# Pre-norm statistic of x: one replicating ones matmul and a full-width root and reciprocal, with the norm semaphores renumbered

A Trainium2 kernel in raw Bass, reviewed for correctness before it was run.

## The reference

~~~python
import math
import numpy as np
import jax
import jax.numpy as jnp
from jax import lax
D_MODEL = 1024
BATCH = 1
SEQ = 256
DEPTH = 2
DEC_BATCH = 1
DEC_SEQ = 64
PAST_LEN = 256
CHUNK = 64
Q_BLOCK = 128
EPS = 1e-6
NEG_INF = -1e30
H_A = 4
DK_A = 32
DV_A = 64
GLA_RANK = 16
GLA_TAU = 16.0
H_D = 4
DK_D = 64
DV_D = 128
H_R = 4
DK_R = 64
DV_R = 64
ROPE_BASE = 10000.0
D_FF = 2816
W_GLA = H_A * DV_A
W_DIFF = H_D * DV_D
W_RET = H_R * DV_R
D_MIX = W_GLA + W_DIFF + W_RET
IN_SPLITS = (GLA_RANK, H_A * DK_A, H_A * DK_A, W_GLA, W_GLA,
             2 * H_D * DK_D, 2 * H_D * DK_D, W_DIFF,
             H_R * DK_R, H_R * DK_R, W_RET, W_RET)
D_IN = 3344
kernel_name = 'hymba_gla_diff_retention_macaron_step'
def _rms_norm(x, g):
    xf = x.astype(jnp.float32)
    y = xf * lax.rsqrt(jnp.mean(xf * xf, axis=-1, keepdims=True) + EPS)
    return (y * g.astype(jnp.float32)).astype(x.dtype)
def _layer_norm(x, g):
    xf = x.astype(jnp.float32)
    xc = xf - jnp.mean(xf, axis=-1, keepdims=True)
    y = xc * lax.rsqrt(jnp.mean(xc * xc, axis=-1, keepdims=True) + EPS)
    return (y * g.astype(jnp.float32)).astype(x.dtype)
def _swiglu(h, w_up, w_down):
    gate, up = jnp.split(h @ w_up, 2, axis=-1)
    return (jax.nn.silu(gate) * up) @ w_down
def _to_chunks(x, c):
    b, t, h, d = x.shape
    return x.reshape(b, t // c, c, h, d).transpose(1, 0, 3, 2, 4)
def _from_chunks(o):
    n, b, h, c, d = o.shape
    return o.transpose(1, 0, 3, 2, 4).reshape(b, n * c, h, d)
def _rotary(x, pos):
    half = x.shape[-1] // 2
    inv = ROPE_BASE ** (-jnp.arange(half, dtype=jnp.float32) / half)
    ang = pos.astype(jnp.float32)[:, None] * inv[None, :]
    cos = jnp.cos(ang)[None, :, None, :]
    sin = jnp.sin(ang)[None, :, None, :]
    xf = x.astype(jnp.float32)
    x1, x2 = xf[..., :half], xf[..., half:]
    return jnp.concatenate([x1 * cos - x2 * sin, x1 * sin + x2 * cos], axis=-1).astype(x.dtype)
def _gla_chunked(q, k, v, log_a, s0):
    t = q.shape[1]
    c = min(CHUNK, t)
    tri = jnp.tril(jnp.ones((c, c), dtype=bool))
    def step(s, inp):
        qc, kc, vc, ac = inp
        b = jnp.cumsum(ac, axis=2)
        rel = jnp.where(tri[:, :, None], b[:, :, :, None, :] - b[:, :, None, :, :], -jnp.inf)
        scores = jnp.einsum('bhtsd,bhsd->bhts', qc[:, :, :, None, :] * jnp.exp(rel), kc)
        o = jnp.einsum('bhts,bhsv->bhtv', scores, vc) + jnp.einsum('bhtd,bhdv->bhtv', qc * jnp.exp(b), s)
        b_last = b[:, :, -1]
        s_new = jnp.exp(b_last)[..., None] * s + jnp.einsum(
            'bhsd,bhsv->bhdv', kc * jnp.exp(b_last[:, :, None, :] - b), vc)
        return s_new, o
    xs = tuple(_to_chunks(a.astype(jnp.float32), c) for a in (q, k, v, log_a))
    s_fin, o = lax.scan(step, s0.astype(jnp.float32), xs)
    return _from_chunks(o), s_fin.astype(s0.dtype)
def _retention_chunked(q, k, v, s0):
    t = q.shape[1]
    c = min(CHUNK, t)
    lg = jnp.log(1.0 - 2.0 ** (-5.0 - jnp.arange(H_R, dtype=jnp.float32)))
    idx = jnp.arange(c, dtype=jnp.float32)
    tri = idx[:, None] >= idx[None, :]
    dec = jnp.exp(jnp.where(tri[None], (idx[:, None] - idx[None, :])[None] * lg[:, None, None], -jnp.inf))
    q_dec = jnp.exp((idx[None, :] + 1.0) * lg[:, None])
    k_dec = jnp.exp((c - 1.0 - idx[None, :]) * lg[:, None])
    c_dec = jnp.exp(c * lg)
    def step(s, inp):
        qc, kc, vc = inp
        scores = jnp.einsum('bhtd,bhsd->bhts', qc, kc) * dec[None]
        o = jnp.einsum('bhts,bhsv->bhtv', scores, vc) + jnp.einsum(
            'bhtd,bhdv->bhtv', qc * q_dec[None, :, :, None], s)
        s_new = c_dec[None, :, None, None] * s + jnp.einsum(
            'bhsd,bhsv->bhdv', kc * k_dec[None, :, :, None], vc)
        return s_new, o
    xs = tuple(_to_chunks(a.astype(jnp.float32), c) for a in (q, k, v))
    s_fin, o = lax.scan(step, s0.astype(jnp.float32), xs)
    return _from_chunks(o), s_fin.astype(s0.dtype)
def _diff_attention(q, k, v, q_pos, k_pos, lam):
    b, tq = q.shape[0], q.shape[1]
    qb = min(Q_BLOCK, tq)
    nb = tq // qb
    kf = k.astype(jnp.float32) * DK_D ** -0.5
    vf = v.astype(jnp.float32)
    slopes = 2.0 ** (-8.0 * jnp.arange(1, H_D + 1, dtype=jnp.float32) / H_D)
    k_chunk = k_pos // CHUNK
    q_blocks = q.astype(jnp.float32).reshape(b, nb, qb, H_D, 2, DK_D).swapaxes(0, 1)
    p_blocks = q_pos.reshape(nb, qb)
    def one_block(args):
        qblk, pblk = args
        s = jnp.einsum('bqhmd,bkhmd->bmhqk', qblk, kf)
        dist = jnp.abs(pblk[:, None] - k_pos[None, :]).astype(jnp.float32)
        visible = k_chunk[None, :] <= (pblk // CHUNK)[:, None]
        s = jnp.where(visible, s - slopes[:, None, None] * dist, NEG_INF)
        p = jax.nn.softmax(s, axis=-1)
        a = p[:, 0] - lam * p[:, 1]
        return jnp.einsum('bhqk,bkhv->bqhv', a, vf)
    o = lax.map(one_block, (q_blocks, p_blocks))
    return o.swapaxes(0, 1).reshape(b, tq, H_D, DV_D)
def _mixer(h, l, P, past_k, past_v, s_gla0, s_ret0):
    b, t, _ = h.shape
    past_len = 0 if past_k is None else past_k.shape[1]
    pos = past_len + jnp.arange(t)
    z = h @ P['w_in'][l]
    offs = [int(o) for o in np.cumsum(IN_SPLITS)[:-1]]
    a_lr, gq, gk, gv, gr, dq, dk, dv, rq, rk, rv, rg = jnp.split(z, offs, axis=-1)
    q_a = gq.reshape(b, t, H_A, DK_A) * DK_A ** -0.5
    k_a = gk.reshape(b, t, H_A, DK_A)
    v_a = gv.reshape(b, t, H_A, DV_A)
    log_a = jax.nn.log_sigmoid((a_lr @ P['w_gla_a2'][l] + P['b_gla_a'][l]).astype(jnp.float32)) / GLA_TAU
    o_a, s_gla = _gla_chunked(q_a, k_a, v_a, log_a.reshape(b, t, H_A, DK_A), s_gla0)
    o_a = _rms_norm(o_a.astype(h.dtype), P['gla_norm'][l]).reshape(b, t, W_GLA) * jax.nn.silu(gr)
    q_d = dq.reshape(b, t, H_D, 2, DK_D)
    k_rows = dk.reshape(b, t, H_D, 2 * DK_D)
    v_rows = dv.reshape(b, t, H_D, DV_D)
    if past_k is None:
        k_all, v_all = k_rows, v_rows
    else:
        k_all = jnp.concatenate([past_k.astype(k_rows.dtype), k_rows], axis=1)
        v_all = jnp.concatenate([past_v.astype(v_rows.dtype), v_rows], axis=1)
    lam_p = P['diff_lambda'][l].astype(jnp.float32)
    lam_init = 0.8 - 0.6 * math.exp(-0.3 * l)
    lam = jnp.exp(jnp.sum(lam_p[0] * lam_p[1])) - jnp.exp(jnp.sum(lam_p[2] * lam_p[3])) + lam_init
    o_d = _diff_attention(q_d, k_all.reshape(b, past_len + t, H_D, 2, DK_D), v_all,
                          pos, jnp.arange(past_len + t), lam)
    o_d = (_rms_norm(o_d.astype(h.dtype), P['diff_subln'][l]) * (1.0 - lam_init)).reshape(b, t, W_DIFF)
    q_r = _rotary(rq.reshape(b, t, H_R, DK_R), pos)
    k_r = _rotary(rk.reshape(b, t, H_R, DK_R), pos) * DK_R ** -0.5
    v_r = rv.reshape(b, t, H_R, DV_R)
    o_r, s_ret = _retention_chunked(q_r, k_r, v_r, s_ret0)
    o_r = _layer_norm(o_r.astype(h.dtype), P['ret_norm'][l]).reshape(b, t, W_RET) * jax.nn.silu(rg)
    out = jnp.concatenate([o_a, o_d, o_r], axis=-1) @ P['w_out'][l]
    return out, k_rows, v_rows, s_gla, s_ret
def _layer(x, l, P, past_k, past_v, s_gla0, s_ret0):
    h = _rms_norm(x, P['ffn1_norm_pre'][l])
    x = x + 0.5 * _rms_norm(_swiglu(h, P['ffn1_w_up'][l], P['ffn1_w_down'][l]), P['ffn1_norm_post'][l])
    h = _rms_norm(x, P['mix_norm_pre'][l])
    m, k_rows, v_rows, s_gla, s_ret = _mixer(h, l, P, past_k, past_v, s_gla0, s_ret0)
    x = x + _rms_norm(m, P['mix_norm_post'][l])
    h = _rms_norm(x, P['ffn2_norm_pre'][l])
    x = x + 0.5 * _rms_norm(_swiglu(h, P['ffn2_w_up'][l], P['ffn2_w_down'][l]), P['ffn2_norm_post'][l])
    return x, k_rows, v_rows, s_gla, s_ret
def setup_inputs(seed: int = 0) -> dict:
    key = jax.random.key(seed)
    ks = jax.random.split(key, 24)
    f32 = jnp.float32
    def nrm(k, shape, scale):
        return jax.random.normal(k, shape, f32) * scale
    def gain(k, shape):
        return 1.0 + 0.05 * jax.random.normal(k, shape, f32)
    return {
        'x_prompt': nrm(ks[0], (BATCH, SEQ, D_MODEL), 1.0),
        'x_sample': nrm(ks[1], (DEC_BATCH, DEC_SEQ, D_MODEL), 1.0),
        'cache_diff_k': nrm(ks[2], (DEPTH, DEC_BATCH, PAST_LEN, H_D, 2 * DK_D), 1.0),
        'cache_diff_v': nrm(ks[3], (DEPTH, DEC_BATCH, PAST_LEN, H_D, DV_D), 1.0),
        'state_gla': nrm(ks[4], (DEPTH, DEC_BATCH, H_A, DK_A, DV_A), 1.0),
        'state_ret': nrm(ks[5], (DEPTH, DEC_BATCH, H_R, DK_R, DV_R), 1.0),
        'ffn1_norm_pre': gain(ks[6], (DEPTH, D_MODEL)),
        'ffn1_w_up': nrm(ks[7], (DEPTH, D_MODEL, 2 * D_FF), D_MODEL ** -0.5),
        'ffn1_w_down': nrm(ks[8], (DEPTH, D_FF, D_MODEL), D_FF ** -0.5),
        'ffn1_norm_post': gain(ks[9], (DEPTH, D_MODEL)),
        'mix_norm_pre': gain(ks[10], (DEPTH, D_MODEL)),
        'w_in': nrm(ks[11], (DEPTH, D_MODEL, D_IN), D_MODEL ** -0.5),
        'w_gla_a2': nrm(ks[12], (DEPTH, GLA_RANK, H_A * DK_A), GLA_RANK ** -0.5),
        'b_gla_a': nrm(ks[13], (DEPTH, H_A * DK_A), 0.1),
        'gla_norm': gain(ks[14], (DEPTH, H_A, DV_A)),
        'diff_lambda': nrm(ks[15], (DEPTH, 4, DK_D), 0.1),
        'diff_subln': gain(ks[16], (DEPTH, DV_D)),
        'ret_norm': gain(ks[17], (DEPTH, H_R, DV_R)),
        'w_out': nrm(ks[18], (DEPTH, D_MIX, D_MODEL), D_MIX ** -0.5),
        'mix_norm_post': gain(ks[19], (DEPTH, D_MODEL)),
        'ffn2_norm_pre': gain(ks[20], (DEPTH, D_MODEL)),
        'ffn2_w_up': nrm(ks[21], (DEPTH, D_MODEL, 2 * D_FF), D_MODEL ** -0.5),
        'ffn2_w_down': nrm(ks[22], (DEPTH, D_FF, D_MODEL), D_FF ** -0.5),
        'ffn2_norm_post': gain(ks[23], (DEPTH, D_MODEL)),
    }
def reference(x_prompt, x_sample, cache_diff_k, cache_diff_v, state_gla, state_ret,
              ffn1_norm_pre, ffn1_w_up, ffn1_w_down, ffn1_norm_post,
              mix_norm_pre, w_in, w_gla_a2, b_gla_a, gla_norm, diff_lambda, diff_subln,
              ret_norm, w_out, mix_norm_post,
              ffn2_norm_pre, ffn2_w_up, ffn2_w_down, ffn2_norm_post):
    P = {
        'ffn1_norm_pre': ffn1_norm_pre, 'ffn1_w_up': ffn1_w_up, 'ffn1_w_down': ffn1_w_down,
        'ffn1_norm_post': ffn1_norm_post, 'mix_norm_pre': mix_norm_pre, 'w_in': w_in,
        'w_gla_a2': w_gla_a2, 'b_gla_a': b_gla_a, 'gla_norm': gla_norm, 'diff_lambda': diff_lambda,
        'diff_subln': diff_subln, 'ret_norm': ret_norm, 'w_out': w_out, 'mix_norm_post': mix_norm_post,
        'ffn2_norm_pre': ffn2_norm_pre, 'ffn2_w_up': ffn2_w_up, 'ffn2_w_down': ffn2_w_down,
        'ffn2_norm_post': ffn2_norm_post,
    }
    bp = x_prompt.shape[0]
    xp, xs = x_prompt, x_sample
    kp, vp, gp, rp = [], [], [], []
    ksm, vsm, gsm, rsm = [], [], [], []
    for l in range(DEPTH):
        xp, k_, v_, g_, r_ = _layer(xp, l, P, None, None,
                                    jnp.zeros((bp, H_A, DK_A, DV_A), x_prompt.dtype),
                                    jnp.zeros((bp, H_R, DK_R, DV_R), x_prompt.dtype))
        kp.append(k_); vp.append(v_); gp.append(g_); rp.append(r_)
        xs, k_, v_, g_, r_ = _layer(xs, l, P, cache_diff_k[l], cache_diff_v[l], state_gla[l], state_ret[l])
        ksm.append(k_); vsm.append(v_); gsm.append(g_); rsm.append(r_)
    new_k_prompt = jnp.stack(kp)
    new_v_prompt = jnp.stack(vp)
    state_gla_prompt = jnp.stack(gp)
    state_ret_prompt = jnp.stack(rp)
    new_k_sample = jnp.stack(ksm)
    new_v_sample = jnp.stack(vsm)
    state_gla_sample = jnp.stack(gsm)
    state_ret_sample = jnp.stack(rsm)
    return (xp, xs, new_k_prompt, new_v_prompt, state_gla_prompt, state_ret_prompt,
            new_k_sample, new_v_sample, state_gla_sample, state_ret_sample)
_drawn_inputs = setup_inputs
def setup_inputs(seed=0):
    import zlib
    import numpy as np
    out = dict(_drawn_inputs(seed))
    spreads = {}
    factors = {'diff_lambda': 3.473}
    for name, (base, spread) in spreads.items():
        noise = np.random.default_rng([zlib.crc32(name.encode()), seed]).standard_normal(out[name].shape)
        drawn = base * np.exp(spread * noise) if base else spread * noise
        out[name] = jnp.asarray(drawn.astype(out[name].dtype))
    for name, factor in factors.items():
        out[name] = (out[name] * factor).astype(out[name].dtype)
    return out
~~~

## The kernel before

This version passed the check below.

Parts that the change does not touch are left out, as marked.

~~~python
from contextlib import ExitStack
import numpy as np
import concourse.bass as bass
from concourse import mybir
F32 = mybir.dt.float32
F32R = mybir.dt.float32r
U8 = mybir.dt.uint8
ACT = mybir.ActivationFunctionType
ALU = mybir.AluOpType
AX = mybir.AxisListType
P = 128
DEPTH, D, D_FF, D_IN = 2, 1024, 2816, 3344
T_P, T_S, PAST = 256, 64, 256
T = T_P + T_S
KD = D // P
KF = D_FF // P
TOK = (0, 128, 192)
EPS = 1e-6
RANK, H, DK_A, DV_A, DK_D, DV_D, DK_R, DV_R = 16, 4, 32, 64, 64, 128, 64, 64
C_BIAS, C_GLA, C_ATT, C_RET, C_LAM, C_ATT1, C_MAPS = 0, 1, 3, 4, 6, 7, 8
PARAMS = 6 * KD + 9
ROW_B = 6 * 2 * KD
ROW_GLA, ROW_ATT, ROW_RET = ROW_B + 2, ROW_B + 6, ROW_B + 8
ROWS = ROW_B + 12
THIRD = ((0, 8), (8, 15), (15, 22))
N_UP, N_DOWN, N_MIX, N_OUT = 2 * KF, 3 * KD, 27, KD
U_F1, U_MIX = 0, N_UP + N_DOWN
U_OUT = U_MIX + N_MIX
U_F2 = U_OUT + N_OUT
UNITS = U_F2 + N_UP + N_DOWN
SLOTS = 6
X_IN_BANK = (4, 5, 7)
X_BANK, Y_BANK = (0, 1, 4, 5, 7, 6), (0, 1, 4, 5, 7, 2)
G_F1, G_MIX = 0, KF + KD
G_OUT = G_MIX + N_MIX
G_F2 = G_OUT + N_OUT
GROUPS = G_F2 + KF + KD
GQ, GK, GV, RQ, RK, RV, GR, RG = 0, 1, 2, 4, 6, 8, 22, 24
DQ, DKK, DV = (10, 13, 16, 19), (11, 14, 17, 20), (12, 15, 18, 21)
NZ = 26
W_IN_TILE = (0, 1, 2, 3, 18, 19, 20, 21, 22, 23, 6, 10, 14, 7, 11, 15, 8, 12, 16, 9, 13, 17, 4, 5, 24, 25)
ROW_AT = {0: (0, 2), 1: (2, 2), 6: (4, 2), 7: (6, 2), 2: (8, 1), 3: (9, 1)}
HEAD_ORDER = (2, 3, 4, 5, 0, 1, 6, 7)
STAT_OF = {"b": 4, "c": 5}
STAT_BANK = {"b": 4, "c": 6}
LEVELS = (128, 64, 32, 16, 8, 4, 2, 1, 0)
SPLITS = DKK + DV + (GV, GV + 1, RV, RV + 1)
ATT = [(h, b) for h in range(H) for b in range(3)]
KEYS = (1, 2, 3)
BIAS_AT = (0, 128, 384)
OPENING = 4
PIECES = 8
G_BANK = tuple(v if v < OPENING + 2 else (v - OPENING - 2) % 3 for v in range(N_MIX))
G_PRIOR = tuple(max([w for w in range(v) if G_BANK[w] == G_BANK[v]], default=None) for v in range(N_MIX))
# ... lines 55 to 58 left out
SCHEDULE = (
# ... lines 60 to 156 left out
MILESTONES = milestones()
READER = {"tok": ("act", "tok"), "rot": ("dve", "rot"), "ret_kt": ("act", "ret_kt"), "ketok": ("act", "ketok"), "ret_s": ("dve", "ret_s"),
          "ret_state": ("dve", "ret_state"), "ret_o": ("dve", "ret_o"), "ret_mu": ("dve", "ret_xc")}
SHARED = [(kind, "" if not arg else arg[0]) for kind, *arg in SCHEDULE if kind in READER and (kind, *arg) not in (("rot", 0), ("rot", 1))]
ROT_BANK = (6, 7, 3, 3)
def constants():
# ... lines 163 to 171 left out
    add("lam", np.tile(np.concatenate([lam, 1.0 - lam])[None, :], (P, 1)))
# ... lines 173 to 219 left out
def build(nc, ins, outs, table_at):
    ctx = ExitStack()
    with ctx:
        def sb(name, shape, dt=F32):
            return ctx.enter_context(nc.sbuf_tensor(name, shape, dt))
        def sem(name):
            return ctx.enter_context(nc.semaphore(name))
# ... lines 227 to 232 left out
        NCONST = sum(n for _, n in table_at.values())
        FIRST = table_at["rot"][0]
        N_PAR = 16 * 10
# ... lines 236 to 313 left out
        ps = ctx.enter_context(nc.psum_tensor("ps", [P, 8, 512], F32))
        ps_g, ps_m = ps[:, 0:4, :], ps[:, 4:8, :]
        ps_stat, ps_rs = ps[:, 6, :], ps[:, 7, :]
        x_out = const[:, table_at["cos"][0]:table_at["cos"][0] + 3 * D].rearrange("p (i c) -> p i c", i=3)
        def half(i, hf):
            return i, slice(hf * 512, hf * 512 + 512)
        def slot(l, u):
# ... lines 321 to 328 left out
        masks_loaded = sem("masks_loaded")
        par_mm = sem("par_mm")
        raw_in = [sem(f"raw_in{s}") for s in range(SLOTS)]
        w_hi, w_lo, w_used = sem("w_hi"), sem("w_lo"), sem("w_used")
        evac = sem("evac")
        x_new = sem("x_new")
        y_norm = sem("y_norm")
        xn_hi, xn_lo = sem("xn_hi"), sem("xn_lo")
        sq_x = sem("sq_x")
        x_sum_lo, x_sum_hi = sem("sum_of_first_squares"), sem("sum_of_last_squares")
        x_add = sem("x_add")
        ss_mm = sem("ss_mm")
        ss_sqrt = sem("ss_sqrt")
        inv_out = sem("inv_out")
        rs_mm = sem("rs_mm")
        up_mul, silu, prod = sem("gate_scaled"), sem("silu_done"), sem("hidden_product")
        hid_hi, hid_lo = sem("hid_hi"), sem("hid_lo")
        y_sq = sem("y_sq")
        y_acc = sem("y_acc")
# ... lines 348 to 371 left out
        def _(sp):
# ... lines 373 to 391 left out
            sp.dma_start(x_in[:, 0:2, :], ins["x_prompt"][0].rearrange("(i p) c -> p i c", p=P)).then_inc(x_loaded, 16)
            sp.dma_start(x_in[0:64, 2, :], ins["x_prompt"][0, TOK[2]:T_P, :]).then_inc(x_loaded, 16)
            sp.dma_start(x_in[64:128, 2, :], ins["x_sample"][0]).then_inc(x_loaded, 16)
            for l in range(DEPTH):
# ... lines 396 to 432 left out
        def _(pool):
# ... lines 434 to 437 left out
            def sum_x(l, n):
                for k in range(5, KD):
# ... lines 440 to 442 left out
                    i = pool.tensor_tensor(ssum_x[:, :], y[:, 4, :] if k == 5 else ssum_x[:, :], y[:, k, :], ALU.add)
                    i.then_inc(x_add if k < KD - 1 else x_sum_hi, 1)
            def dist(l, n):
                c = LEVELS[n]
# ... lines 447 to 464 left out
            for l in range(DEPTH):
                sum_x(l, 0)
                if l == 0:
# ... lines 468 to 473 left out
                    pool.dma_start(mask[:, :, :].rearrange("p a b -> p (a b)"), ins["masks"]).then_inc(masks_loaded, 16)
                pool.wait_ge(w_used, SLOTS + l * UNITS + U_MIX)
                then_pass(pool)
                pool.dma_start(kc_raw, ins["cache_diff_k"][bass.ds(l, 1), 0].rearrange("a (i p) h d -> p (a i) (h d)", p=P)
# ... lines 478 to 526 left out
            for hf in range(2):
                r, c = half(2, hf)
                pool.wait_ge(y_scaled, hf + 1)
                pool.tensor_tensor(x_out[:, r, c], x_out[:, r, c], x_in[:, r, c], ALU.add).then_inc(y_last, 1)
# ... lines 531 to 533 left out
        def _(pe):
            pe.sem_inc(w_used, SLOTS)
            def product(out, s, blk, xh, xl, first, last):
                w = slice(blk * P, blk * P + P)
                pe.matmul(out, w_h[s][:, w], xl, start=first, stop=False)
                pe.matmul(out, w_l[s][:, w], xh, start=False, stop=False)
                return pe.matmul(out, w_h[s][:, w], xh, start=False, stop=last)
            def tile_part(s, bank, k0, k1, order=range(KD), xh=xn_h, xl=xn_l):
                for i in range(k0, k1):
                    k = order[i]
                    mm = product(ps[:, bank, 0:T], s, k, xh[:, k, :], xl[:, k, :], i == 0, i == KD - 1)
                if k1 == KD:
                    mm.then_inc(w_used, 1)
            def opening_step(l, u0, n, i, order=range(KD), xh=xn_h, xl=xn_l):
                pe.wait_ge(xn_lo, (l * 4 + n) * KD + i + 1)
                for t in range(OPENING):
                    if i == 0:
                        pe.wait_ge(w_lo, l * UNITS + u0 + t + 1)
                    tile_part(slot(l, u0 + t), t, i, i + 1, order, xh, xl)
            def opening(l, u0, n, norm, m):
                for i in range(KD):
                    opening_step(l, u0, n, i)
                    if i == KD - 2:
                        stat_x(l, norm, m)
                spread(l, norm)
            def stat_x(l, n, m):
                pe.wait_ge(x_sum_lo, l * 3 + m + 1)
                for i in range(3):
                    pe.matmul(ps_stat[:, i:i + 1], ssum[:, TOK[i]:TOK[i] + P], C("ones")[:, 0:1], start=i == 0, stop=False,
                              skip_group_check=True)
                pe.wait_ge(x_sum_hi, l * 3 + m + 1)
                for i in range(3):
                    mm = pe.matmul(ps_stat[:, i:i + 1], ssum_x[:, TOK[i]:TOK[i] + P], C("ones")[:, 0:1], start=False, stop=True,
                                   skip_group_check=True)
                mm.then_inc(ss_mm, 1)
            def stat_y(l, n, m):
                pe.wait_ge(y_acc, (l * 3 + m + 1) * (KD - 1) + 2)
                for i in range(3):
                    pe.matmul(ps_stat[:, i:i + 1], ssum[:, TOK[i]:TOK[i] + P], C("ones")[:, 0:1], start=i == 0, stop=False,
                              skip_group_check=True)
                pe.wait_ge(y_sq, (l * 3 + m + 1) * KD)
                for i in range(3):
                    mm = pe.matmul(ps_stat[:, i:i + 1], sq[1][:, TOK[i]:TOK[i] + P], C("ones")[:, 0:1], start=False, stop=True,
                                   skip_group_check=True)
                mm.then_inc(ss_mm, 1)
            def spread(l, n):
                pe.wait_ge(inv_out, l * 6 + n + 1)
                for i in range(3):
                    mm = pe.matmul(ps_rs[:, TOK[i]:TOK[i] + P], inv[:, i:i + 1].broadcast_to([P, P]), C("ident"),
                                   start=True, stop=True)
                mm.then_inc(rs_mm, 1)
            def keep_busy(n):
                for _ in range(n):
                    pe.matmul(ps_stat[:, 128:384], C("ident"), const[:, 0:256], start=True, stop=True, skip_group_check=True)
            def ffn(l, u0, g0, norm, n, m):
                def up_pair(i, q, free):
                    pe.wait_ge(w_lo, 6 * i + (l * UNITS + u0 + 2 * q + 2))
                    if free:
                        pe.wait_ge(evac, 3 * i + (l * GROUPS + g0 + q - 2))
                    for g in range(2):
                        tile_part(slot(l, u0 + 2 * q + g), 2 * q + g, 0, KD)
                opening(l, u0, n, norm, m)
                up_pair(0, 2, False)
                with pe.Fori(1, KF // 3) as i:
                    for q in range(3):
                        up_pair(i, q, True)
                up_pair(KF // 3, 0, True)
                def down_pair(i):
                    for b in range(2):
                        pe.wait_ge(evac, 2 * i + (l * GROUPS + g0 + KF + b - 1))
                        for t, (a, z_) in enumerate(THIRD):
# ... lines 605 to 608 left out
                                mm = product(ps[:, 2 + b, 0:T], slot(l, u), k - a, hid_h[:, k, :], hid_l[:, k, :], k == 0, k == KF - 1)
                            mm.then_inc(w_used, 1)
                with pe.Fori(0, KD // 2 - 1) as i:
                    down_pair(i)
                last = l == DEPTH - 1 and norm == 4
                if last:
                    pe.wait_ge(evac, l * GROUPS + g0 + KF)
                    turned(x, X_BANK, 0, KD, x_turn)
                down_pair(KD // 2 - 1)
                stat_y(l, norm + 1, norm // 2)
                if last:
                    pe.wait_ge(evac, l * GROUPS + g0 + KF + KD - 1)
                    pe.wait_ge(x_turned, 6)
                    turned(y, Y_BANK, 0, KD - 1, y_turn)
                    pe.wait_ge(evac, l * GROUPS + g0 + KF + KD)
                    turned(y, Y_BANK, KD - 1, KD, y_turn)
                else:
                    spread(l, norm + 1)
                    keep_busy(6)
            def turned(t, banks, k0, k1, done):
                for k in range(k0, k1):
                    for i in range(3):
                        mm = pe.transpose(ps[:, banks[2 * i + k // 4], (k % 4) * P:(k % 4) * P + P], t[:, k, TOK[i]:TOK[i] + P],
                                          C("ident"))
                    if k % 4 == 3:
                        mm.then_inc(done, 1)
            pe.wait_ge(x_loaded, 4 * 16)
            for k in range(KD):
                if k >= 3:
                    pe.wait_ge(x_new, k - 2)
                for i in range(3):
                    mm = pe.transpose(ps[:, X_IN_BANK[k % 3], TOK[i]:TOK[i] + P], x_in[:, i, k * P:(k + 1) * P], C("ident"))
                mm.then_inc(x_mm, 1)
                if k == 1:
# ... lines 643 to 646 left out
            def heads_out(bank, j, sc, v_tok, s0, q0):
# ... lines 648 to 651 left out
                for h in pair:
                    pe.matmul(out(h)[:, 0:256], v(h, 0), s(h)[:, 256:512], start=True, stop=False, skip_group_check=True)
                for h in pair:
                    pe.matmul(out(h)[:, 128:256], v(h, 1), s(h)[:, 0:128], start=False, stop=False, skip_group_check=True)
                for h in pair:
                    pe.matmul(out(h)[:, 256:320], v(h, 2), s(h)[:, 192:256], start=False, stop=False, skip_group_check=True)
                for h in pair:
                    mm = pe.matmul(out(h)[:, 256:320], s0(h), q0(h), start=False, stop=True, skip_group_check=True)
                return mm
            def shared_free(l, kind, n=""):
# ... lines 662 to 667 left out
            def mixer_step(l, kind, n):
# ... lines 669 to 812 left out
                elif kind == "stat":
# ... lines 814 to 822 left out
                    else:
                        for i in range(3):
                            mm = pe.matmul(ps[:, STAT_BANK[n], T + i:T + i + 1], z[:, STAT_OF[n], TOK[i]:TOK[i] + P], C("head128"), start=True, stop=True,
                                           skip_group_check=True)
                    mark("pe", mm, f"ms_{n}")
                elif kind == "spread":
                    j = HEAD_ORDER.index(n)
                    after(pe, l, "dve", {4: "inv_b", 5: "inv_c"}.get(n, "inv_a"))
# ... lines 831 to 834 left out
                    else:
                        for i in range(3):
                            mm = pe.matmul(ps[:, bank, TOK[i]:TOK[i] + P], inv_h[:, n - 4, i:i + 1].broadcast_to([P, P]), C("ident"),
                                           start=True, stop=True)
                    mark("pe", mm, f"spread{n}")
                elif kind == "out":
                    if n == 0:
                        pe.wait_ge(evac, l * GROUPS + G_MIX + N_MIX)
                        after(pe, l, "act", "sqrt_a")
                    opening_step(l, U_OUT, 2, n, HEAD_ORDER, xw_h, xw_l)
            for l in range(DEPTH):
                ffn(l, U_F1, G_F1, 0, 0, 0)
                opening(l, U_MIX, 1, 2, 1)
                pe.wait_ge(tables_loaded, PIECES * 16)
                pe.wait_ge(pick_loaded, 16)
                for kind, *arg in SCHEDULE:
                    if kind == "part":
                        v, k0, k1 = arg
                        if k0 == 0:
                            pe.wait_ge(w_lo, l * UNITS + U_MIX + v + 1)
                            if G_PRIOR[v] is not None:
                                pe.wait_ge(evac, l * GROUPS + G_MIX + G_PRIOR[v] + 1)
                        tile_part(slot(l, U_MIX + v), G_BANK[v], k0, k1)
                    else:
                        mixer_step(l, kind, arg[0] if arg else None)
                for v in range(OPENING, N_OUT):
                    pe.wait_ge(w_lo, l * UNITS + U_OUT + v + 1)
                    if v >= 6:
                        pe.wait_ge(evac, l * GROUPS + G_OUT + v - 5)
                    tile_part(slot(l, U_OUT + v), v % 6, 0, KD, HEAD_ORDER, xw_h, xw_l)
                stat_y(l, 3, 1)
                spread(l, 3)
                keep_busy(6)
                ffn(l, U_F2, G_F2, 4, 3, 2)
        @block.scalar
        def _(act):
            act.dma_start(const[:, 0:FIRST], ins["tables"][:, 0:FIRST]).then_inc(x_loaded, 16)
            norms = ("ffn1_norm_pre", "ffn1_norm_post", "mix_norm_pre", "mix_norm_post", "ffn2_norm_pre", "ffn2_norm_post")
            for n, name in enumerate(norms):
                r = n * DEPTH * KD
                act.dma_start(par_in[r:r + DEPTH * KD, :], ins[name].rearrange("l (k p) -> (l k) p", p=P)).then_inc(par_loaded, 16)
# ... lines 876 to 882 left out
            act.dma_start(lam_in[:, :, :, :].rearrange("p l a b -> p (l a b)"),
                          ins["diff_lambda"].rearrange("(o l) a b -> o (l a b)", o=1).broadcast_to([P, DEPTH * 4 * DK_D])
                          ).then_inc(lam_loaded, 16)
            def tile(t, k):
                return t[:, k, :] if isinstance(k, int) else t[:, bass.ds(k, 1), :].rearrange("p a t -> p (a t)")
            def split_hi(l, n, k, src, gain):
                scale = 1.0 if gain is None else gains[l][:, gain, k:k + 1]
                dst = xw_h if gain is None else xn_h
                act.activation(dst[:, k, :], src[:, k, :], ACT.Copy, scale=scale).then_inc(xn_hi, 1)
            def root(l, n, half=False):
                act.wait_ge(ss_mm, l * 6 + n + 1)
                act.activation(var[:, 0:3], ps_stat[:, 0:3], ACT.Sqrt, scale=(4.0 if half else 1.0) / D).then_inc(ss_sqrt, 1)
            def pre(l, n, norm, m, u0):
                def square(k):
                    act.activation(y[:, k, :], x[:, k, :], ACT.Square).then_inc(sq_x, 1)
                for k in range(KD):
                    act.wait_ge(x_new, (l * 3 + m) * KD + k + 1)
                    split_hi(l, n, k, x, norm)
                    if l == 0 and n == 0 and k < 2:
                        hi(act, l, u0 + k + 2)
                    if k:
                        square(k - 1)
                square(KD - 1)
                for v in (4, 5):
                    hi(act, l, u0 + v)
                act.preload_act_table(ACT.Sqrt)
                root(l, norm)
            def y_tile(l, m, i, phase, bank, b, gain, used):
                act.wait_ge(w_used, used)
                act.wait_ge(y_acc, l * 3 * (KD - 1) + (m + (phase * (KD - 1) + 1)))
                act.activation(sq[b][:, :], ps[:, bank, 0:T], ACT.Square).then_inc(y_sq, 1)
                scale = gains[l][:, gain, m:m + 1] if i is None else gains[l][:, gain, bass.ds(m, 1)]
                act.activation(tile(y, m), ps[:, bank, 0:T], ACT.Copy, scale=scale).then_inc(evac, 1)
            def ffn(l, u0, norm, n):
                f, phase = norm // 4, norm // 2
                pre(l, n, norm, phase, u0)
                act.preload_act_table(ACT.Silu)
                def up_step(i, q, ahead, late):
# ... lines 921 to 944 left out
                with act.Fori(0, KD // 2 - 1) as i:
                    for b in range(2):
                        for t in range(2):
                            hi(act, l, d0 + 3 * b + t + 5, i)
                        y_tile(l, 2 * i + b, i, phase, 2 + b, b, norm + 1, 6 * i + (SLOTS + l * UNITS + d0 + 3 * b + 3))
                        hi(act, l, d0 + 3 * b + 7, i)
                m = KD - 2
                last = l == DEPTH - 1 and f == 1
                if last:
                    for hf in range(2):
                        act.wait_ge(x_turn, hf + 1)
                        for i in range(3):
                            r, c = half(i, hf)
                            act.activation(x_out[:, r, c], ps[:, X_BANK[2 * i + hf], :], ACT.Copy).then_inc(x_turned, 1)
                for t in range(2):
                    hi(act, l, d0 + 3 * m + t + 5)
                y_tile(l, m, None, phase, 2, 0, norm + 1, SLOTS + l * UNITS + d0 + 3 * m + 3)
                for t in range(3):
                    hi(act, l, d0 + 3 * m + t + 7)
                act.preload_act_table(ACT.Sqrt)
                y_tile(l, m + 1, None, phase, 3, 1, norm + 1, SLOTS + l * UNITS + d0 + 3 * m + 6)
                root(l, norm + 1, half=True)
            def mixer_step(l, kind, n):
                bank3 = ps[:, 3, :]
                rows3 = bank3[:, 0:3 * P].rearrange("p (i c) -> p i c", i=3)
                if kind == "past":
                    after(act, l, "pe", f"kct{n}")
                    mark("act", act.activation(kc_t[:, :, n * P:(n + 1) * P], ps_m[:, n, :].rearrange("p (h c) -> p h c", h=H),
                                               ACT.Copy), f"kct{n}")
                elif kind == "tok":
                    dst = dk_tok[:, :, n, :] if n < 4 else dv_tok[:, :, n - 4, :] if n < 8 else \
# ... lines 976 to 978 left out
                elif kind == "logit":
                    after(act, l, "pe", "logit")
                    mark("act", act.activation(wgt[0][:, :], ps[:, 7, 0:T], ACT.Abs, bias=smalls[l][:, C_BIAS:C_BIAS + 1]), "abs")
                    act.drain()
                    act.activation(wgt[0][:, :], wgt[0][:, :], ACT.Exp, scale=-1.0)
                    act.drain()
                    mark("act", act.activation(wgt[0][:, :], wgt[0][:, :], ACT.Ln, bias=1.0), "softplus")
                elif kind == "weight":
                    c = LEVELS[n]
                    w = wgt[n % 2][:, 0:T_P if c >= 64 else T].rearrange("p (b c) -> p b c", c=2 * c)
                    after(act, l, "pool", f"dist{n}")
                    act.activation(w[:, :, 0:c], w[:, :, 0:c], ACT.Exp, scale=-1.0 / 16)
                    mark("act", act.activation(w[:, :, c:2 * c], w[:, :, c:2 * c], ACT.Exp, scale=1.0 / 16), f"weight{n}")
                elif kind == "level":
                    if n == 8:
# ... lines 994 to 1044 left out
                elif kind == "root":
                    dst, src = (root_a, bank3[0:44, 0:T]) if n == "a" else (var_h[:, STAT_OF[n] - 4, :], ps[:, STAT_BANK[n], T:T + 3])
                    after(act, l, "pe", f"ms_{n}")
                    mark("act", act.activation(dst, src, ACT.Sqrt, bias=C("eps")[0:44 if n == "a" else P, :]), f"sqrt_{n}")
                elif kind == "gates":
                    act.wait_ge(evac, l * GROUPS + G_MIX + N_MIX)
                    mark("act", act.activation(z[:, GR:GR + 4, :], z[:, GR:GR + 4, :], ACT.Silu), "gates")
                elif kind == "spread":
                    after(act, l, "dve", f"head{n}")
                    split_hi(l, 2, n, y, None)
# ... lines 1055 to 1059 left out
            for l in range(DEPTH):
                ffn(l, U_F1, 0, 0)
                if l == 0:
                    act.wait_ge(lam_s, 1)
                    act.activation(lam_e[:, :], lam_e[:, :], ACT.Exp).then_inc(lam_s, 1)
                pre(l, 1, 2, 1, U_MIX)
                for v in range(6, 9):
                    hi(act, l, U_MIX + v)
                for kind, *arg in SCHEDULE:
                    if kind == "part":
                        if arg[2] == KD:
                            hi(act, l, U_MIX + arg[0] + 5)
                    else:
                        mixer_step(l, kind, arg[0] if arg else None)
                for v in range(N_OUT):
                    y_tile(l, v, None, 1, v % 6, v % 2, 3, SLOTS + l * UNITS + U_OUT + v + 1)
                    if v < 5:
                        hi(act, l, U_OUT + 6 + v)
                    if v == N_OUT - 2:
                        hi(act, l, U_F2 + 3)
                root(l, 3)
                act.wait_ge(kv_stored, (l + 1) * 64)
                act.wait_ge(st_stored, (l + 1) * 64)
                ffn(l, U_F2, 4, 3)
            act.wait_ge(inv_out, DEPTH * 6)
            for hf in range(2):
                r, c = half(2, hf)
                act.wait_ge(y_turn, hf + 1)
                act.activation(x_in[:, r, c], ps[:, Y_BANK[4 + hf], :], ACT.Copy, scale=inv[:, 2:3]).then_inc(y_scaled, 1)
            for hf in range(2):
                r, c = half(1, hf)
                act.wait_ge(y_rows, 2 * hf + 2)
                act.dma_start(outs["y_prompt"][0, r * P:(r + 1) * P, c], x_out[:, r, c]).then_inc(y_stored, 16)
            act.wait_ge(y_stored, 6 * 16)
        @block.vector
        def _(dve):
# ... lines 1096 to 1132 left out
                return t[:, k, :] if isinstance(k, int) else t[:, bass.ds(k, 1), :].rearrange("p a t -> p (a t)")
            def split_lo(l, n, k, src, gain, at):
                dve.wait_ge(xn_hi, l * 32 + (8 * n + at + 1))
                if gain is None:
                    i = dve.tensor_tensor(xw_l[:, k, :], src[:, k, :], xw_h[:, k, :], ALU.subtract)
                else:
                    i = dve.scalar_tensor_tensor(xn_l[:, k, :], src[:, k, :], gains[l][:, gain, k:k + 1], xn_h[:, k, :],
                                                 ALU.mult, ALU.subtract)
                i.then_inc(xn_lo, 1)
            def root(l, n):
                dve.wait_ge(ss_sqrt, l * 6 + n + 1)
                dve.reciprocal(inv[:, 0:3], var[:, 0:3]).then_inc(inv_out, 1)
                dve.wait_ge(rs_mm, l * 6 + n + 1)
            def add_first(k):
                dve.tensor_tensor(y[:, k, :], y[:, k, :], ps_rs[:, 0:T], ALU.mult).then_inc(y_norm, 1)
            def post(l, n, norm, update):
                if update:
                    add_first(0)
                    dve.drain()
                    dve.tensor_tensor(x[:, 0, :], x[:, 0, :], y[:, 0, :], ALU.add).then_inc(x_new, 1)
                    add_first(1)
                    add_first(2)
# ... lines 1155 to 1160 left out
                        lo(dve, l, 3)
                    if update and k + 3 < KD:
                        add_first(k + 3)
            def sum_x(l, m):
                dve.wait_ge(sq_x, (l * 3 + m) * KD + 4)
                dve.scalar_tensor_tensor(ssum[:, :], y[:, 0, :], D * EPS / P, y[:, 1, :], ALU.add, ALU.add)
                dve.drain()
                dve.tensor_tensor(ssum[:, :], ssum[:, :], y[:, 2, :], ALU.add)
                dve.drain()
                dve.tensor_tensor(ssum[:, :], ssum[:, :], y[:, 3, :], ALU.add).then_inc(x_sum_lo, 1)
            def spread_in(l, norm):
                root(l, norm)
                dve.tensor_copy(rs[:, :], ps_rs[:, 0:T])
                dve.drain()
            def begin(l, n, norm, m, u0, update):
                post(l, n, norm, update)
                sum_x(l, m)
                for v in (4, 5):
                    lo(dve, l, u0 + v)
                if l == 0 and n == 0:
                    lambda_sums()
                if l == 0 and n == 1:
                    lambda_final()
                spread_in(l, norm)
            def add_square(l, m, phase, b):
                dve.drain()
                dve.wait_ge(y_sq, l * 3 * KD + (m + (phase * KD + 1)))
                dve.tensor_tensor(ssum[:, :], ssum[:, :], sq[b][:, :], ALU.add).then_inc(y_acc, 1)
            def ffn(l, u0, g0, norm):
                f, phase = norm // 4, norm // 2
                def up_step(i, q, ahead, late):
                    v = 3 * i + q
                    dve.wait_ge(w_used, 6 * i + (SLOTS + l * UNITS + u0 + 2 * q + 2))
                    dve.tensor_tensor(gate[q][:, :], ps[:, 2 * q, 0:T], rs[:, :], ALU.mult).then_inc(up_mul, 1)
                    dve.tensor_tensor(up[q][:, :], ps[:, 2 * q + 1, 0:T], rs[:, :], ALU.mult).then_inc(evac, 1)
                    for u in ahead:
                        lo(dve, l, u0 + u, i)
# ... lines 1198 to 1210 left out
                for v in range(KF - 4, KF):
                    s, u = v % 3, u0 + 2 * v
                    dve.wait_ge(w_used, SLOTS + l * UNITS + u + 2)
                    dve.tensor_tensor(gate[s][:, :], ps[:, 2 * s, 0:T], rs[:, :], ALU.mult).then_inc(up_mul, 1)
                    dve.tensor_tensor(up[s][:, :], ps[:, 2 * s + 1, 0:T], rs[:, :], ALU.mult).then_inc(evac, 1)
                    lo(dve, l, u + 5)
                    dve.drain()
# ... lines 1218 to 1221 left out
                    dve.tensor_tensor(hid_l[:, v, :], up[s][:, :], hid_h[:, v, :], ALU.subtract).then_inc(hid_lo, 1)
                dve.memset(ssum[:, :], D * EPS / P)
                d0 = u0 + N_UP
                with dve.Fori(0, KD // 2 - 1) as i:
                    for b in range(2):
                        for t in range(2):
                            lo(dve, l, d0 + 3 * b + t + 5, i)
                        add_square(l, 2 * i + b, phase, b)
                        lo(dve, l, d0 + 3 * b + 7, i)
                m = KD - 2
                for t in range(2):
                    lo(dve, l, d0 + 3 * m + t + 5)
                add_square(l, m, phase, 0)
                for t in range(3):
                    lo(dve, l, d0 + 3 * m + t + 7)
                if l == DEPTH - 1 and f == 1:
                    rows_out(l, norm + 1)
                else:
                    root(l, norm + 1)
                    dve.wait_ge(evac, l * GROUPS + g0 + KF + KD)
            def rows_out(l, n):
                dve.wait_ge(ss_sqrt, l * 6 + n + 1)
                dve.reciprocal(inv[:, 0:3], var[:, 0:3]).then_inc(inv_out, 1)
                dve.drain()
                dve.wait_ge(x_turned, 6)
                for hf in range(2):
                    dve.wait_ge(y_turn, hf + 1)
                    for i in range(2):
                        r, c = half(i, hf)
                        dve.scalar_tensor_tensor(x_out[:, r, c], ps[:, Y_BANK[2 * i + hf], :], inv[:, i:i + 1], x_out[:, r, c],
                                                 ALU.mult, ALU.add).then_inc(y_rows, 1)
            def mixer_step(l, kind, n):
# ... lines 1254 to 1258 left out
                elif kind == "decay":
# ... lines 1260 to 1262 left out
                    dve.drain()
                    one = C("ones").broadcast_to([P, T_P])
                    la = qk_w[0][:, 1, :]
                    dve.tensor_tensor_scan(decay[:, 0:T_P], one[:, 0:T_P], la[:, 0:T_P], 0.0, ALU.mult, ALU.add)
# ... lines 1267 to 1403 left out
            for l in range(DEPTH):
# ... lines 1405 to 1411 left out
                def z_tile(v):
                    src = ps[:, G_BANK[v], 0:T]
                    scale = DK_A ** -0.5 if v - 1 == GQ else 0.125 if v - 1 in DQ + (RK, RK + 1) else None
                    dve.wait_ge(w_used, SLOTS + l * UNITS + U_MIX + v + 1)
                    if v == 0:
                        dve.tensor_tensor(alr[0:RANK, :], src[0:RANK, :], rs[0:RANK, :], ALU.mult).then_inc(evac, 1)
                    elif scale is None:
                        dve.tensor_tensor(z[:, v - 1, :], src, rs[:, :], ALU.mult).then_inc(evac, 1)
                    else:
                        dve.scalar_tensor_tensor(z[:, v - 1, :], src, scale, rs[:, :], ALU.mult, ALU.mult).then_inc(evac, 1)
                for v in range(OPENING):
                    z_tile(v)
                for v in (6, 7):
                    lo(dve, l, U_MIX + v)
                for kind, *arg in SCHEDULE:
                    if kind == "part":
                        v, k0, k1 = arg
                        if k1 == KD:
                            z_tile(v)
                            lo(dve, l, U_MIX + v + 4)
                    else:
                        mixer_step(l, kind, arg[0] if arg else None)
                dve.memset(ssum[:, :], D * EPS / P)
                for v in range(N_OUT):
                    if v < KD - 1:
                        add_square(l, v, 1, v % 2)
                    if v < 5:
                        lo(dve, l, U_OUT + 6 + v)
                    if v == N_OUT - 2:
                        lo(dve, l, U_F2 + 3)
                root(l, 3)
                dve.wait_ge(evac, l * GROUPS + G_OUT + N_OUT)
                begin(l, 3, 4, 2, U_F2, True)
                ffn(l, U_F2, G_F2, 4)
        for k, n in reached.items():
            assert n == len(MILESTONES[k]), (k, n, len(MILESTONES[k]))
_INS = ["x_prompt", "x_sample", "cache_diff_k", "cache_diff_v", "state_gla", "state_ret",
        "ffn1_norm_pre", "ffn1_w_up", "ffn1_w_down", "ffn1_norm_post", "mix_norm_pre", "w_in", "w_gla_a2", "b_gla_a",
        "gla_norm", "diff_lambda", "diff_subln", "ret_norm", "w_out", "mix_norm_post",
        "ffn2_norm_pre", "ffn2_w_up", "ffn2_w_down", "ffn2_norm_post"]
_OUTS = {
# ... lines 1453 to 1458 left out
def kernel(**inputs):
# ... lines 1460 to 1462 left out
    from concourse.bass_utils import run_bass_kernel_spmd as _run
    nc = _bacc.Bacc("TRN2", target_bir_lowering=False, num_devices=1)
    tables, table_at, masks = constants()
    arrays, ins, outs = {}, {}, {}
    for name in _INS + ["tables", "masks"]:
        a = _np.ascontiguousarray(tables if name == "tables" else masks if name == "masks" else inputs[name])
        arrays[f"in_{name}_dram"] = a
        ins[name] = nc.dram_tensor(f"in_{name}_dram", a.shape, _mybir.dt.from_np(a.dtype), kind="ExternalInput").ap()
    for name, shape in _OUTS.items():
        outs[name] = nc.dram_tensor(f"out_{name}_dram", shape, F32, kind="ExternalOutput").ap()
# ... lines 1473 to 1476 left out
~~~

## The change

The inverse RMS that precedes each FFN and the mixer used to be reduced to one column per token group, rooted, inverted and then spread back over the partitions by three further matmuls. The new code has VectorE join the two half sums, and a single matmul with an all-ones stationary operand leaves the sum replicated on every partition of `ps_stat[:, 0:T]`. ScalarE takes the root into `sq[0]` and VectorE writes its reciprocal straight into `rs`. This removes the spread and one TensorE round trip from each opening, and the column-statistic semaphores now count only the three post-norms of a layer.

~~~diff
--- before.py
+++ after.py
@@ -334,9 +334,10 @@
         x_new = sem("x_new")
         y_norm = sem("y_norm")
         xn_hi, xn_lo = sem("xn_hi"), sem("xn_lo")
         sq_x = sem("sq_x")
-        x_sum_lo, x_sum_hi = sem("sum_of_first_squares"), sem("sum_of_last_squares")
+        x_sum_hi, x_sum = sem("sum_of_last_squares"), sem("sum_of_squares_of_x")
+        x_stat, x_root = sem("mean_square_of_x_replicated"), sem("root_of_mean_square_of_x")
         x_add = sem("x_add")
         ss_mm = sem("ss_mm")
         ss_sqrt = sem("ss_sqrt")
         inv_out = sem("inv_out")
@@ -549,25 +550,17 @@
                 for t in range(OPENING):
                     if i == 0:
                         pe.wait_ge(w_lo, l * UNITS + u0 + t + 1)
                     tile_part(slot(l, u0 + t), t, i, i + 1, order, xh, xl)
-            def opening(l, u0, n, norm, m):
+            def opening(l, u0, n, m):
                 for i in range(KD):
                     opening_step(l, u0, n, i)
                     if i == KD - 2:
-                        stat_x(l, norm, m)
-                spread(l, norm)
-            def stat_x(l, n, m):
-                pe.wait_ge(x_sum_lo, l * 3 + m + 1)
-                for i in range(3):
-                    pe.matmul(ps_stat[:, i:i + 1], ssum[:, TOK[i]:TOK[i] + P], C("ones")[:, 0:1], start=i == 0, stop=False,
-                              skip_group_check=True)
-                pe.wait_ge(x_sum_hi, l * 3 + m + 1)
-                for i in range(3):
-                    mm = pe.matmul(ps_stat[:, i:i + 1], ssum_x[:, TOK[i]:TOK[i] + P], C("ones")[:, 0:1], start=False, stop=True,
-                                   skip_group_check=True)
-                mm.then_inc(ss_mm, 1)
-            def stat_y(l, n, m):
+                        stat_x(l, m)
+            def stat_x(l, m):
+                pe.wait_ge(x_sum, l * 3 + m + 1)
+                pe.matmul(ps_stat[:, 0:T], C("ones").broadcast_to([P, P]), ssum[:, :], start=True, stop=True).then_inc(x_stat, 1)
+            def stat_y(l, m):
                 pe.wait_ge(y_acc, (l * 3 + m + 1) * (KD - 1) + 2)
                 for i in range(3):
                     pe.matmul(ps_stat[:, i:i + 1], ssum[:, TOK[i]:TOK[i] + P], C("ones")[:, 0:1], start=i == 0, stop=False,
                               skip_group_check=True)
@@ -575,10 +568,10 @@
                 for i in range(3):
                     mm = pe.matmul(ps_stat[:, i:i + 1], sq[1][:, TOK[i]:TOK[i] + P], C("ones")[:, 0:1], start=False, stop=True,
                                    skip_group_check=True)
                 mm.then_inc(ss_mm, 1)
-            def spread(l, n):
-                pe.wait_ge(inv_out, l * 6 + n + 1)
+            def spread(l, m):
+                pe.wait_ge(inv_out, l * 3 + m + 1)
                 for i in range(3):
                     mm = pe.matmul(ps_rs[:, TOK[i]:TOK[i] + P], inv[:, i:i + 1].broadcast_to([P, P]), C("ident"),
                                    start=True, stop=True)
                 mm.then_inc(rs_mm, 1)
@@ -591,9 +584,9 @@
                     if free:
                         pe.wait_ge(evac, 3 * i + (l * GROUPS + g0 + q - 2))
                     for g in range(2):
                         tile_part(slot(l, u0 + 2 * q + g), 2 * q + g, 0, KD)
-                opening(l, u0, n, norm, m)
+                opening(l, u0, n, m)
                 up_pair(0, 2, False)
                 with pe.Fori(1, KF // 3) as i:
                     for q in range(3):
                         up_pair(i, q, True)
@@ -614,17 +607,17 @@
                 if last:
                     pe.wait_ge(evac, l * GROUPS + g0 + KF)
                     turned(x, X_BANK, 0, KD, x_turn)
                 down_pair(KD // 2 - 1)
-                stat_y(l, norm + 1, norm // 2)
+                stat_y(l, norm // 2)
                 if last:
                     pe.wait_ge(evac, l * GROUPS + g0 + KF + KD - 1)
                     pe.wait_ge(x_turned, 6)
                     turned(y, Y_BANK, 0, KD - 1, y_turn)
                     pe.wait_ge(evac, l * GROUPS + g0 + KF + KD)
                     turned(y, Y_BANK, KD - 1, KD, y_turn)
                 else:
-                    spread(l, norm + 1)
+                    spread(l, norm // 2)
                     keep_busy(6)
             def turned(t, banks, k0, k1, done):
                 for k in range(k0, k1):
                     for i in range(3):
@@ -843,9 +836,9 @@
                         after(pe, l, "act", "sqrt_a")
                     opening_step(l, U_OUT, 2, n, HEAD_ORDER, xw_h, xw_l)
             for l in range(DEPTH):
                 ffn(l, U_F1, G_F1, 0, 0, 0)
-                opening(l, U_MIX, 1, 2, 1)
+                opening(l, U_MIX, 1, 1)
                 pe.wait_ge(tables_loaded, PIECES * 16)
                 pe.wait_ge(pick_loaded, 16)
                 for kind, *arg in SCHEDULE:
                     if kind == "part":
@@ -861,10 +854,10 @@
                     pe.wait_ge(w_lo, l * UNITS + U_OUT + v + 1)
                     if v >= 6:
                         pe.wait_ge(evac, l * GROUPS + G_OUT + v - 5)
                     tile_part(slot(l, U_OUT + v), v % 6, 0, KD, HEAD_ORDER, xw_h, xw_l)
-                stat_y(l, 3, 1)
-                spread(l, 3)
+                stat_y(l, 1)
+                spread(l, 1)
                 keep_busy(6)
                 ffn(l, U_F2, G_F2, 4, 3, 2)
         @block.scalar
         def _(act):
@@ -888,10 +881,13 @@
             def split_hi(l, n, k, src, gain):
                 scale = 1.0 if gain is None else gains[l][:, gain, k:k + 1]
                 dst = xw_h if gain is None else xn_h
                 act.activation(dst[:, k, :], src[:, k, :], ACT.Copy, scale=scale).then_inc(xn_hi, 1)
-            def root(l, n, half=False):
-                act.wait_ge(ss_mm, l * 6 + n + 1)
+            def root_x(l, m):
+                act.wait_ge(x_stat, l * 3 + m + 1)
+                act.activation(sq[0][:, :], ps_stat[:, 0:T], ACT.Sqrt, scale=1.0 / D).then_inc(x_root, 1)
+            def root_y(l, m, half):
+                act.wait_ge(ss_mm, l * 3 + m + 1)
                 act.activation(var[:, 0:3], ps_stat[:, 0:3], ACT.Sqrt, scale=(4.0 if half else 1.0) / D).then_inc(ss_sqrt, 1)
             def pre(l, n, norm, m, u0):
                 def square(k):
                     act.activation(y[:, k, :], x[:, k, :], ACT.Square).then_inc(sq_x, 1)
@@ -905,9 +901,9 @@
                 square(KD - 1)
                 for v in (4, 5):
                     hi(act, l, u0 + v)
                 act.preload_act_table(ACT.Sqrt)
-                root(l, norm)
+                root_x(l, m)
             def y_tile(l, m, i, phase, bank, b, gain, used):
                 act.wait_ge(w_used, used)
                 act.wait_ge(y_acc, l * 3 * (KD - 1) + (m + (phase * (KD - 1) + 1)))
                 act.activation(sq[b][:, :], ps[:, bank, 0:T], ACT.Square).then_inc(y_sq, 1)
@@ -962,9 +958,9 @@
                 for t in range(3):
                     hi(act, l, d0 + 3 * m + t + 7)
                 act.preload_act_table(ACT.Sqrt)
                 y_tile(l, m + 1, None, phase, 3, 1, norm + 1, SLOTS + l * UNITS + d0 + 3 * m + 6)
-                root(l, norm + 1, half=True)
+                root_y(l, phase, True)
             def mixer_step(l, kind, n):
                 bank3 = ps[:, 3, :]
                 rows3 = bank3[:, 0:3 * P].rearrange("p (i c) -> p i c", i=3)
                 if kind == "past":
@@ -1076,13 +1072,13 @@
                     if v < 5:
                         hi(act, l, U_OUT + 6 + v)
                     if v == N_OUT - 2:
                         hi(act, l, U_F2 + 3)
-                root(l, 3)
+                root_y(l, 1, False)
                 act.wait_ge(kv_stored, (l + 1) * 64)
                 act.wait_ge(st_stored, (l + 1) * 64)
                 ffn(l, U_F2, 4, 3)
-            act.wait_ge(inv_out, DEPTH * 6)
+            act.wait_ge(inv_out, DEPTH * 3)
             for hf in range(2):
                 r, c = half(2, hf)
                 act.wait_ge(y_turn, hf + 1)
                 act.activation(x_in[:, r, c], ps[:, Y_BANK[4 + hf], :], ACT.Copy, scale=inv[:, 2:3]).then_inc(y_scaled, 1)
@@ -1138,12 +1134,12 @@
                 else:
                     i = dve.scalar_tensor_tensor(xn_l[:, k, :], src[:, k, :], gains[l][:, gain, k:k + 1], xn_h[:, k, :],
                                                  ALU.mult, ALU.subtract)
                 i.then_inc(xn_lo, 1)
-            def root(l, n):
-                dve.wait_ge(ss_sqrt, l * 6 + n + 1)
+            def root_y(l, m):
+                dve.wait_ge(ss_sqrt, l * 3 + m + 1)
                 dve.reciprocal(inv[:, 0:3], var[:, 0:3]).then_inc(inv_out, 1)
-                dve.wait_ge(rs_mm, l * 6 + n + 1)
+                dve.wait_ge(rs_mm, l * 3 + m + 1)
             def add_first(k):
                 dve.tensor_tensor(y[:, k, :], y[:, k, :], ps_rs[:, 0:T], ALU.mult).then_inc(y_norm, 1)
             def post(l, n, norm, update):
                 if update:
@@ -1166,23 +1162,26 @@
                 dve.scalar_tensor_tensor(ssum[:, :], y[:, 0, :], D * EPS / P, y[:, 1, :], ALU.add, ALU.add)
                 dve.drain()
                 dve.tensor_tensor(ssum[:, :], ssum[:, :], y[:, 2, :], ALU.add)
                 dve.drain()
-                dve.tensor_tensor(ssum[:, :], ssum[:, :], y[:, 3, :], ALU.add).then_inc(x_sum_lo, 1)
-            def spread_in(l, norm):
-                root(l, norm)
-                dve.tensor_copy(rs[:, :], ps_rs[:, 0:T])
+                dve.tensor_tensor(ssum[:, :], ssum[:, :], y[:, 3, :], ALU.add)
+                dve.drain()
+                dve.wait_ge(x_sum_hi, l * 3 + m + 1)
+                dve.tensor_tensor(ssum[:, :], ssum[:, :], ssum_x[:, :], ALU.add).then_inc(x_sum, 1)
+            def root_x(l, m):
+                dve.wait_ge(x_root, l * 3 + m + 1)
+                dve.reciprocal(rs[:, :], sq[0][:, :])
                 dve.drain()
             def begin(l, n, norm, m, u0, update):
                 post(l, n, norm, update)
                 sum_x(l, m)
                 for v in (4, 5):
                     lo(dve, l, u0 + v)
+                root_x(l, m)
                 if l == 0 and n == 0:
                     lambda_sums()
                 if l == 0 and n == 1:
                     lambda_final()
-                spread_in(l, norm)
             def add_square(l, m, phase, b):
                 dve.drain()
                 dve.wait_ge(y_sq, l * 3 * KD + (m + (phase * KD + 1)))
                 dve.tensor_tensor(ssum[:, :], ssum[:, :], sq[b][:, :], ALU.add).then_inc(y_acc, 1)
@@ -1234,14 +1233,14 @@
                 add_square(l, m, phase, 0)
                 for t in range(3):
                     lo(dve, l, d0 + 3 * m + t + 7)
                 if l == DEPTH - 1 and f == 1:
-                    rows_out(l, norm + 1)
+                    rows_out(l, phase)
                 else:
-                    root(l, norm + 1)
+                    root_y(l, phase)
                     dve.wait_ge(evac, l * GROUPS + g0 + KF + KD)
-            def rows_out(l, n):
-                dve.wait_ge(ss_sqrt, l * 6 + n + 1)
+            def rows_out(l, m):
+                dve.wait_ge(ss_sqrt, l * 3 + m + 1)
                 dve.reciprocal(inv[:, 0:3], var[:, 0:3]).then_inc(inv_out, 1)
                 dve.drain()
                 dve.wait_ge(x_turned, 6)
                 for hf in range(2):
@@ -1438,9 +1437,9 @@
                     if v < 5:
                         lo(dve, l, U_OUT + 6 + v)
                     if v == N_OUT - 2:
                         lo(dve, l, U_F2 + 3)
-                root(l, 3)
+                root_y(l, 1)
                 dve.wait_ge(evac, l * GROUPS + G_OUT + N_OUT)
                 begin(l, 3, 4, 2, U_F2, True)
                 ffn(l, U_F2, G_F2, 4)
         for k, n in reached.items():
~~~

## The check

The check is the build for the chip, then a run in the instruction-level simulator with its race detector on. The run must end, and the outputs must be finite and agree with the reference within bounds. The ways it can end:

A. it passes
B. a data race: two accesses to the same memory (SBUF, PSUM or DRAM) that nothing orders, a PSUM bank conflict among them
C. a semaphore race: a wait that different increments can meet, or an increment or clear that is not ordered with a wait and can change what the wait sees
D. deadlock or hang: instructions wait on each other for ever, whether the build finds the cycle, the simulator stops, or the run times out
E. NaN or inf turns up in an output or on the way
F. wrong values: finite, but they differ from the reference by more than the check allows
G. a read of memory that was never written or still holds another tile's data, or an access out of bounds
H. the build refuses the kernel: no space, an operand or instruction that the hardware rules do not allow, or a check of the builder such as low-precision accumulation
I. the chip stops the program with an error

## The review, before the run

**Place that deserves the least trust.** `opening` used to end in `spread(l, norm)`, whose wait on `inv_out` held TensorE until ScalarE had read bank 6 and VectorE had finished its prologue. That wait is gone, so every later TensorE write must find its order elsewhere.

- **Bank 6, FFN.** `root_x` reads `ps_stat[:, 0:T]` on ScalarE. `up_pair(0, 2, False)` writes banks 4 and 5. Later pairs wait on `evac`, which VectorE increments only after `root_x` waited on `x_root`. The next writes to bank 6 are `stat_y`, or `turned(x, …)` in the last layer, and both come after that.
- **Bank 6, mixer.** Parts use `G_BANK` 0 to 5. `rot` 0 uses bank 6 and is exempt from `SHARED`, but it consumes z tiles that VectorE scales by `rs`, hence after `x_root`. Its own wait is not shown.
- **Bank 7.** The last `add_first` read of `ps_rs` precedes the last `xn_lo` increment. `opening_step` waits for all eight of those. The logit needs `alr`, which comes later still.
- **Banks 4 and 5 in the second FFN.** ScalarE's `y_tile` reads are covered by `dve.wait_ge(evac, l * GROUPS + G_OUT + N_OUT)` before `begin`, and then by `xn_lo`.

**`sq[0]` gains a use.**
- Its last old reader is `add_square(6)` on VectorE. ScalarE overwrites it only after `x_stat`, which follows `x_sum` from VectorE.
- The next `y_tile` write waits on `w_used` of a down or out unit. That unit depends on values VectorE made from `rs`, so the reciprocal has already read `sq[0]`.

**`ssum` and `ssum_x`.**
- VectorE drains, waits `x_sum_hi` ≥ l*3+m+1, then adds. The Pool engine increments `x_sum_hi` once per `sum_x`.
- The Pool engine's next overwrite follows the next round's squares, which follow this read.
- `dve.memset(ssum…)` comes after `x_root`, so after the matmul read.

**Counts.**
- `x_sum`, `x_stat` and `x_root` each rise once per (l, m), m = 0, 1, 2, with a single producer each.
- `ss_mm` and `ss_sqrt` reach 6.
- `inv_out` gets 3 in layer 0, then 2 from `root_y` and 1 from `rows_out`. That is 6, matching `act.wait_ge(inv_out, DEPTH * 3)`.
- `rs_mm` reaches 5. Its last wait is 1*3+1+1 = 5, and the final FFN uses `rows_out`, which does not wait on it.

**Deadlock.** VectorE now blocks on `x_sum_hi` before `lo` of units 4 and 5. ScalarE issues all eight squares before `hi` of 4 and 5, and the opening needs only units 0 to 3. The Pool sum therefore does not depend on those `lo` calls. `x_sum` also precedes nothing that it needs itself.

**Operands.**
- `C("ones").broadcast_to([P, T_P])` in `decay` implies a one-column table, so `broadcast_to([P, P])` is legal. `inv[:, i:i + 1].broadcast_to([P, P])` is the precedent as a stationary operand.
- 320 fp32 columns fit one 2 KiB bank, as the Trainium skill's PSUM page requires.
- The matmul starts and stops its own group. It drops `skip_group_check`, but no bank-6 group is open: the `stat_y` columns are stopped and `keep_busy` is start-and-stop.

**Numerics.** Each partition adds `D * EPS / P` once. Summed over 128 partitions and scaled by 1/D this gives mean + EPS. No unwritten column is read, since `sq[0]` and `rs` are both T wide.

**Remaining doubt.** `lambda_sums` and `lambda_final` now run after `rs` is written. A hidden scratch use of `rs` would spoil it. Their visible buffers are `lam_in` and `lam_e`. Hidden lines might also still wait on an old semaphore count, though the visible users were all renumbered.

Chances: A 86%, B 4%, C 1%, D 3%, E 1%, F 2%, G 1%, H 2%, I 0%.

Forecast: A

## The result

The version passed the check. It also gave the right result on a Trainium2 chip.

## Why

The run ended clean in the simulator with its race detector on, and it was right on a chip. The reasons below come from reading the code; none of the slips named was run.

**TensorE loses a wait.** The old `opening` ended in `spread(l, norm)`, which waited on `inv_out`, so TensorE could not run ahead of the root. Now it goes straight from the opening to the next matmuls. In the FFN these are `up_pair(0, 2, False)`, which writes banks 4 and 5, while ScalarE may still be reading bank 6 in `root_x`. The older readers of banks 4 and 5 are closed earlier: VectorE passes the `evac` wait before `begin` (for the very first opening `x_new` itself marks the reads of the loading transposes), its `x_new` leads to `xn_hi` and `xn_lo`, and `opening_step` waits for all eight of those. The next pair waits for `evac` at `3 * i + (l * GROUPS + g0 + q - 2)`. With i = 1 and q = 0 that is one group, and VectorE reaches that group only after `dve.wait_ge(x_root, l * 3 + m + 1)`. Had that unguarded pair been placed in bank 6, nothing shown would have ordered it after the read in `root_x`.

**Bank 6 before the new matmul.** Its last reader is `root_y`, except at the very first opening, where no `root_y` has run yet. The PE side passed `pe.wait_ge(inv_out, l * 3 + m + 1)` in `spread` before `keep_busy`, so that read is over. The new matmul has `start=True`, so old bits and old columns do not matter.

**`sq[0]` as scratch.** VectorE's last `add_square` on it comes before `x_sum` in program order, and `x_sum` leads through `x_stat` to ScalarE's write. The reciprocal that reads it carries no increment. The next `y_tile` is held back by its `w_used` wait: the down or out unit it waits for is computed from values that VectorE scaled by `rs` after the reciprocal. The `y_acc` wait in `y_tile` counts `add_square` increments and says nothing about the reciprocal. A `y_tile` that nothing ordered after the reciprocal would have raced here.

**`ssum` and `ssum_x`.** VectorE drains, waits for `x_sum_hi`, adds, and only then raises `x_sum`. The matmul's read of `ssum` is over before `x_root`, hence before `dve.memset(ssum[:, :], D * EPS / P)`. Pool rewrites `ssum_x` for the next round from squares of an `x` that is updated only after VectorE's later `y_norm` increments.

**Counts.** `ss_mm` and `ss_sqrt` rise three times per layer. `inv_out` rises three times in layer 0; in layer 1 it rises twice in `root_y` and once in `rows_out`, giving 6. ScalarE waits for `DEPTH * 3` = 6. Had that wait stayed at `DEPTH * 6` = 12, ScalarE would have hung at the end. `rs_mm` reaches 5, and the last wait on it asks for 1*3 + 1 + 1 = 5.

**Progress.** VectorE now waits for Pool before `lo` of units 4 and 5. The squares that Pool sums are issued on ScalarE before `hi` of those units, and TensorE's opening uses units 0 to 3. In the visible lines nothing VectorE waits for there needs what it does afterwards.

**Value.** `D * EPS / P` enters once per partition. The all-ones stationary operand sums 128 partitions into every row, so `scale=1.0 / D` gives the mean square plus EPS. In the old code `C("ones")[:, 0:1]` was the moving operand; used as the stationary operand without the broadcast, it would give only one output row.

**Not settled.** `SCHEDULE` and many mixer lines are left out, so the order of the early mixer steps on bank 6 rests on the passing run rather than on lines that can be quoted. The same holds for what `lambda_sums` uses as scratch.

## On a chip

The chip run gave the right result, so nothing is known to be open for this version. One clean run does not prove the order on bank 6: the Trainium skill's PSUM page says that the hardware neither stalls nor arbitrates when two engines meet in one bank and quadrant, so a missing order need not show in every run; it depends on whether the accesses overlap or land in the wrong order. Beyond that page, this rests on the code.

## The review in hindsight

The forecast was right. The deciding step was to ask what the deleted wait had been ordering: "That wait is gone, so every later TensorE write must find its order elsewhere." The review then found a replacement for banks 4 to 7 and recounted the renumbered semaphores to 6 and 5. The `sq[0]` step also named the right chain, through `w_used` and `rs`.

One real gap: for the mixer, the list of TensorE writes after the opening names the parts and `rot` 0 for bank 6. It omits the `past` step, whose ScalarE half reads `ps_m[:, n, :]`, that is, banks 4 to 7. With `PAST` = 256 and column blocks `n * P` there are two such tiles, so n is 0 or 1 and the banks are 4 and 5, clear of `root_x`. That line and `PAST` were visible and would have closed the point. `rot` 1, in bank 7 by `ROT_BANK`, was not named either; the same `xn_lo` argument covers the `add_first` reads of that bank.

## What to carry to other kernels

When a change deletes a round trip between engines, list what the deleted wait ordered besides its own data, and find a replacement for each later write of the engine that now runs ahead, bank by bank. When a shared counter is split or renumbered, add up the increments over every trip and compare the total with each wait, the one at the kernel's tail included. When a scratch buffer gains a reader that raises no semaphore, find the data chain that holds back its next writer.
